# A change to a kernel

A Trainium2 kernel in raw Bass. Each change is traced through the code before it is run; then its result is given, and at the end why.

## The inputs

From the reference program:

~~~python
D_MODEL = 1024
BATCH = 1
SEQ = 512
DEPTH = 1
GRID_W = 64
N_MEM = 256
EPS = 1e-6
Q_BLOCK = 128
NA_HEADS = 8
NA_HEAD_DIM = 64
NA_WIN_R = 8
NA_WIN_C = 16
MLA_HEADS = 8
MLA_NOPE = 64
MLA_ROPE = 32
MLA_V = 64
MLA_Q_RANK = 384
MLA_KV_RANK = 256
ROPE_BASE = 10000.0
MEM_HEADS = 4
MEM_HEAD_DIM = 128
N_EXPERTS = 16
EC_FACTOR = 2
EXPERT_FF = 1024
NA_W = NA_HEADS * NA_HEAD_DIM
MLA_W = MLA_HEADS * MLA_V
MEM_W = MEM_HEADS * MEM_HEAD_DIM
N_BRANCH = 3
IN_SIZES = [NA_W, NA_W, NA_W, MLA_Q_RANK, MLA_KV_RANK, MLA_ROPE, MEM_W, N_BRANCH * D_MODEL]
IN_COLS = int(sum(IN_SIZES))
IN_SPLITS = [int(v) for v in np.cumsum(IN_SIZES)[:-1]]
kernel_name = 'hybrid_na_mla_mem_ec_block'
_drawn_inputs = setup_inputs
def setup_inputs(seed: int = 0) -> dict:
    key = jax.random.key(seed)
    ks = jax.random.split(key, 24)
    L = DEPTH
    nrm = lambda k, shape: jax.random.normal(k, shape, jnp.float32)
    w = lambda k, shape, fan_in: nrm(k, shape) * (fan_in ** -0.5)
    gain = lambda k, shape: 1.0 + 0.05 * nrm(k, shape)
    return {
        'x': nrm(ks[0], (BATCH, SEQ, D_MODEL)),
        'mem': nrm(ks[1], (BATCH, N_MEM, D_MODEL)),
        'g_mix': gain(ks[2], (L, D_MODEL)),
        'w_in': w(ks[3], (L, D_MODEL, IN_COLS), D_MODEL),
        'na_rpb': 0.1 * nrm(ks[4], (L, NA_HEADS, 2 * NA_WIN_R - 1, 2 * NA_WIN_C - 1)),
        'mla_q_norm': gain(ks[5], (L, MLA_Q_RANK)),
        'w_mla_uq': w(ks[6], (L, MLA_Q_RANK, MLA_HEADS * (MLA_NOPE + MLA_ROPE)), MLA_Q_RANK),
        'mla_kv_norm': gain(ks[7], (L, MLA_KV_RANK)),
        'w_mla_ukv': w(ks[8], (L, MLA_KV_RANK, MLA_HEADS * (MLA_NOPE + MLA_V)), MLA_KV_RANK),
        'g_mem': gain(ks[9], (L, D_MODEL)),
        'w_mem_kv': w(ks[10], (L, D_MODEL, 2 * MEM_W), D_MODEL),
        'w_o_na': w(ks[11], (L, NA_W, D_MODEL), NA_W),
        'w_o_mla': w(ks[12], (L, MLA_W, D_MODEL), MLA_W),
        'w_o_mem': w(ks[13], (L, MEM_W, D_MODEL), MEM_W),
        'w_out': w(ks[14], (L, D_MODEL, D_MODEL), D_MODEL),
        'g_ffn': gain(ks[15], (L, D_MODEL)),
        'w_router': w(ks[16], (L, D_MODEL, N_EXPERTS), D_MODEL),
        'b_router': 0.01 * nrm(ks[17], (L, N_EXPERTS)),
        'w_gate': w(ks[18], (L, N_EXPERTS, D_MODEL, EXPERT_FF), D_MODEL),
        'w_up': w(ks[19], (L, N_EXPERTS, D_MODEL, EXPERT_FF), D_MODEL),
        'w_down': w(ks[20], (L, N_EXPERTS, EXPERT_FF, D_MODEL), EXPERT_FF),
        'g_final': gain(ks[21], (D_MODEL,)),
    }
def setup_inputs(seed=0):
    import zlib
    import numpy as np
    out = dict(_drawn_inputs(seed))
    spreads = {}
    factors = {'g_mix': 3.988,
     'na_rpb': 4.811,
     'mla_q_norm': 8.0,
     'mla_kv_norm': 8.0,
     'g_mem': 7.014,
     'b_router': 64.0,
     'g_ffn': 8.0}
    for name, (base, spread) in spreads.items():
        noise = np.random.default_rng([zlib.crc32(name.encode()), seed]).standard_normal(out[name].shape)
        drawn = base * np.exp(spread * noise) if base else spread * noise
        out[name] = __import__('jax').numpy.asarray(drawn.astype(out[name].dtype))
    for name, factor in factors.items():
        out[name] = (out[name] * factor).astype(out[name].dtype)
    return out
~~~

## The kernel

This version passes the check below. Parts that the changes do not touch are left out, as marked.

~~~python
from contextlib import ExitStack
import numpy as np
import concourse.bass as bass
from concourse import mybir
F32 = mybir.dt.float32
F32R = mybir.dt.float32r
U32 = mybir.dt.uint32
ACT = mybir.ActivationFunctionType
ALU = mybir.AluOpType
AX = mybir.AxisListType
P = 128
D = 1024
S = 512
GRID_W = 64
ROWS = S // GRID_W
N_MEM = 256
EPS = 1e-6
NA_HEADS, NA_DIM = 8, 64
WIN_R, WIN_C = 8, 16
MLA_HEADS, NOPE, ROPE, MLA_V = 8, 64, 32, 64
Q_RANK, KV_RANK = 384, 256
ROPE_BASE = 10000.0
MEM_HEADS, MEM_DIM = 4, 128
N_EXP, FF = 16, 1024
CAP = 2 * S // N_EXP
NA_W = NA_HEADS * NA_DIM
MEM_W = MEM_HEADS * MEM_DIM
MLA_QK = NOPE + ROPE
KB = D // P
TB = S // P
MB = N_MEM // P
PAIRS = N_EXP // 2
HALF = D // 2
C_Q, C_K, C_V = 0, NA_W, 2 * NA_W
C_CQ = 3 * NA_W
C_CKV = C_CQ + Q_RANK
C_KR = C_CKV + KV_RANK
C_QM = C_KR + ROPE
C_GATE = C_QM + MEM_W
MASKED = -1.0e30
QUARTERS = 4
NORM_PARTS = 4
LOWEST = -3.0e38
G_MIX, G_MEM, G_Q, G_KV, G_FFN = 0, KB, 2 * KB, 2 * KB + 3, 2 * KB + 5
GAIN_ROWS = 3 * KB + 5
COLS_PER_TILE = P // ROWS
RPB_R, RPB_C = 2 * WIN_R - 1, 2 * WIN_C - 1
TOEP_U = 3 * COLS_PER_TILE
RPB_PITCH, RPB_PAD = 64, 16
RPB_BUF = ROWS * NA_HEADS * ROWS * RPB_PITCH
SLOT_FIRST, SLOT_PREV, SLOT_MID, SLOT_NEXT, SLOT_LAST = range(5)
SLOTS = [(SLOT_FIRST, 0, True, False), (SLOT_PREV, -1, True, False), (SLOT_MID, 0, True, True),
         (SLOT_NEXT, 1, False, True), (SLOT_LAST, 0, False, True)]
def key_tiles(qb):
    return list(range(max(qb - 1, 0), min(qb + 1, TB - 1) + 1))
def table_slots(qb):
    if qb == 0:
        return SLOT_FIRST, SLOT_NEXT - SLOT_FIRST, 2
    if qb == TB - 1:
        return SLOT_PREV, SLOT_LAST - SLOT_PREV, 2
    return SLOT_PREV, 1, 3
def plan():
    jobs, steps = [], []
    def job(src, c0, n, kb):
        jobs.append((src, c0, n, kb))
        return len(jobs) - 1
    def tile(kind, args, j=None):
        steps.append(("tile", kind, args, j, 0))
    def pieces(kind, args, j, n_k, n):
        cuts = list(range(0, n_k, n))
        return ([[("part", kind, args, j, k, k + n)] for k in cuts[:-1]]
                + [[("tile", kind, args, j, cuts[-1])]])
    def weave(phase, numbers, fillers):
        n = 0
        for i, u in enumerate(numbers):
            steps.append(("unit", u, phase))
            end = len(fillers) * (i + 1) // len(numbers)
            for f in fillers[n:end]:
                steps.extend(f)
            n = end
            steps.append(("turn", u, phase))
# ... lines 82 to 109 left out
    woven = []
# ... lines 111 to 119 left out
        woven[-1].append(("end", j))
    behind = 4 * 4
    woven.insert(behind, [("tile", "ssq", ("q",), None, 0)])
    for n in range(7):
        woven[behind + 2 + n].append(("norm", "q", n))
    weave(0, range(na, mem), woven)
    woven = []
    j = job("in", C_CKV, 256, KB)
    for i in range(2):
        woven += pieces("ckv", (i, i), j, KB, 2)
    woven[-1].append(("end", j))
    woven.insert(2, [("rope_load",)])
    woven += [[], [("tile", "ssq", ("kv",), None, 0)], [("norm", "kv", n) for n in range(2)],
              [("norm", "kv", n) for n in range(2, 6)], []]
    weave(0, range(mem, mla + DRAIN), woven)
    j = job("in", C_KR - NOPE, MLA_QK, KB)
    steps.append(("latent", 0, 5))
    tile("kpe", (), j)
    steps.append(("rotate_key",))
    steps.append(("end", j))
    for c in range(2):
        j = job("uq", 4 * MLA_QK * c, 4 * MLA_QK, Q_RANK // P)
        if c == 0:
            j_kv = job("ukv", 0, 1024, KV_RANK // P)
            for i in range(4):
                tile("uq", (i, i), j)
                tile("uk", (i,), j_kv)
            steps.append(("end", j))
    for i in (4, 5):
        tile("uk", (i,), j_kv)
    for i in range(4, 8):
        tile("uq", (i, i - 4), j)
        if i < 6:
            tile("uk", (i + 2,), j_kv)
    woven = [[("tile", "vmla", (t,), j_kv, 0)] for t in range(TB)]
    woven[-1] += [("end", j_kv), ("end", j)]
    weave(1, range(mla, mla + COPY_LAG), woven)
    weave(1, range(mla + COPY_LAG, len(UNITS) + DRAIN), [])
    for n, (br, wo) in enumerate(((0, "o_na"), (2, "o_mem"), (1, "o_mla"))):
        for half in range(2):
            j = job(wo, 512 * half, 512, 4)
            for i in range(4):
                tile("o", (br, i), j)
            steps.append(("end", j))
            for c in range(2):
                j = job("in", C_GATE + br * D + 512 * half + 256 * c, 256, KB)
# ... lines 166 to 186 left out
    for n, st in enumerate(steps):
# ... lines 188 to 196 left out
        if queued and (st[0] == "latent" or st[0] in ("tile", "part") and st[3] == queued[0][1]):
# ... lines 198 to 202 left out
    steps = ordered
    return jobs, steps
def units_of(branch):
    if branch == "mem":
        return [(branch, g, qb, None) for g in range(2) for qb in range(TB)]
    return [(branch, g, qb, hp) for g in range(4) for qb in range(TB) for hp in range(2)]
UNITS, FIRST_UNIT, GROUPS = [], {}, []
# ... lines 210 to 214 left out
NORM_LAG, TURN_LAG, COPY_LAG, VALUE_LAG, OUT_LAG = 1, 2, 3, 4, 5
DRAIN = OUT_LAG
PHASES = [(0, FIRST_UNIT["mla"]), (FIRST_UNIT["mla"], len(UNITS))]
def unit_at(step, lag=0):
    _, i, phase = step
    first, end = PHASES[phase]
    return i - lag if first <= i - lag < end else None
def group_ending(step, lag):
    u = unit_at(step, lag)
    return next((n for n, g in enumerate(GROUPS) if u is not None and g[3] - 1 == u), None)
def copier(u):
    return int(u % 4 == 3)
def copies_until(u, which):
    return sum(copier(v) == which for v in range(u))
def group_of(u):
    return next(n for n, g in enumerate(GROUPS) if g[2] <= u < g[3])
def width_of(branch, qb):
    return P * len(key_tiles(qb)) if branch == "na" else S
def build(nc, ins, out):
    jobs, steps = plan()
    n_jobs = len(jobs)
    acc_of, part_acc, y_acc, bank_of = {}, {}, {}, {}
# ... lines 237 to 239 left out
    for n, st in enumerate(steps):
        if st[0] in ("tile", "part"):
# ... lines 242 to 269 left out
    def uses_until(b, n):
        return sum(bank_of[a] == b for a in range(n))
    acc_at = {}
    for n, st in enumerate(steps):
# ... lines 274 to 277 left out
    n_phase = [y_acc[5] + 2, y_acc[9] + 1]
    with ExitStack() as ctx:
        base = -(-nc.sbuf_base // 64) * 64
        def at(name, shape, off, dt=F32):
            return nc.alloc_sbuf_tensor_at(name, shape, dt, offset=base + off)
        K = 1024
# ... lines 284 to 332 left out
        h_tok = at("h_tok", [P, TB, D], 0)
# ... lines 334 to 339 left out
        R = 176 * K
# ... lines 341 to 350 left out
        down_w = [at(f"down_w{c}", [P, 4, D], off * K) for c, off in enumerate((160, 32))]
# ... lines 352 to 358 left out
        one_hot = at("one_hot", [P, S], 196 * K, F32R)
# ... lines 360 to 363 left out
        SM = 206 * K
# ... lines 365 to 375 left out
        bank = [ctx.enter_context(nc.psum_tensor(f"bank{i}", [P, 512], F32)) for i in range(8)]
        ACC, SC, TR = bank[0:3], bank[3:6], bank[6:8]
        rpb_rows = nc.dram_tensor("rpb_rows", (ROWS, NA_HEADS * ROWS, RPB_PITCH), F32, kind="Internal").ap()
        hn_rows = nc.dram_tensor("hn_rows", (S, D), F32, kind="Internal").ap()
        def sem(name):
            return ctx.enter_context(nc.semaphore(name))
# ... lines 382 to 384 left out
        rope_in, bias_in, resid_in, route_in = (sem(x) for x in ("rope_in", "bias_in", "resid_in", "route_in"))
# ... lines 386 to 390 left out
        acc_done = sem("acc_done")
# ... lines 392 to 394 left out
        latent_ready, rope_ready, kpe_spread = sem("latent_ready"), sem("rope_ready"), sem("kpe_spread")
        score_done, max_done, exp_done, p_ready, t_done = (sem(x) for x in ("score_done", "max_done", "exp_done", "p_ready", "t_done"))
        pt_done = [sem("pt_done_act"), sem("pt_done_dve")]
        silu_ready, gate_used, merged_hi, merged_lo = sem("silu_ready"), sem("gate_used"), sem("merged_hi"), sem("merged_lo")
        dve_seq = sem("dve_seq")
        hsq_done, hsum_ready, hroot_done, hr_ready, hr_stored = (sem(x) for x in ("hsq_done", "hsum_ready", "hroot_done", "hr_ready", "hr_stored"))
        hnt_ps, hnt_ready, routed, tok_ready = sem("hnt_ps"), sem("hnt_ready"), sem("routed"), sem("tok_ready")
        logit_ready, logit_tok, soft_in, soft_exp, aff_ready, aff_ps, top_ready, top_ps, slots_ready = (
            sem(x) for x in ("logit_ready", "logit_tok", "soft_in", "soft_exp", "aff_ready", "aff_ps", "top_ready", "top_ps", "slots_ready"))
        xs_in, xs_tr, xs_t_ready = sem("xs_in"), sem("xs_tr"), sem("xs_t_ready")
        gu_in = [[sem(f"gu_in{i}{c}") for c in range(4)] for i in range(2)]
        down_in = [sem(f"down_in{c}") for c in range(2)]
        chunk_used = sem("chunk_used")
        gate_mm, up_mm, sig_ready, hid_ready, hid_tr, hid_t_ready, down_mm, y_hi_ready, y_ready, hot_ready, comb_ps, summed = (
            sem(x) for x in ("gate_mm", "up_mm", "sig_ready", "hid_ready", "hid_tr", "hid_t_ready", "down_mm", "y_hi_ready", "y_ready",
                             "hot_ready", "comb_ps", "summed"))
        fin_g_in, fin_sq, fin_root, fin_inv, fin_ready, out_done = (sem(x) for x in ("fin_g_in", "fin_sq", "fin_root", "fin_inv", "fin_ready", "out_done"))
        w_src = {"in": ins["w_in"][0], "mem_kv": ins["w_mem_kv"][0], "uq": ins["w_mla_uq"][0],
                 "ukv": ins["w_mla_ukv"][0], "o_na": ins["w_o_na"][0], "o_mla": ins["w_o_mla"][0],
                 "o_mem": ins["w_o_mem"][0], "out": ins["w_out"][0]}
        grid = "(r c) d -> c r d"
        x_dram = ins["x"][0].rearrange(grid, r=ROWS)
        out_dram = out[0].rearrange(grid, r=ROWS)
        def job_shape(j):
            return jobs[j][3], jobs[j][2]
        def w_view(t, j):
            kb, n = job_shape(j)
            return t[:, 0:kb * n].rearrange("p (k n) -> p k n", k=kb)
        def wait_read(eng, n):
            for b in range(3):
                if uses_until(b, n) > 0:
                    eng.wait_ge(acc_free[b], uses_until(b, n))
        def wait_tile_read(eng, a):
            eng.wait_ge(acc_free[bank_of[a]], use_of[a] + 1)
        def wait_acc_bank(eng, a):
            if use_of[a] > 0:
                eng.wait_ge(acc_free[bank_of[a]], use_of[a])
        def quarters(j, q, end):
            n = jobs[j][2] * jobs[j][3] // QUARTERS
            return slice(n * q, n * end)
        def y_part(parts, br, g, hp):
            return parts[{"na": 0, "mla": 1, "mem": 2}[br], 2 * g + hp if br == "mem" else g]
        def probs_out(eng, u, which):
# ... lines 438 to 441 left out
            if u == first and GROUPS[g][:2] == ("mla", 0):
                eng.wait_ge(acc_done, acc_at["vmla", TB - 1] + 1)
            elif u == first and g >= 2:
                eng.wait_ge(acc_done, y_acc[g - 2] + (2 if GROUPS[g - 2][0] == "mem" else 1))
            buf = probs_t[g % 2]
            cols = slice(P * qb, P * qb + P)
            if br == "mem":
                dst = buf[:, :, 0:2, cols]
                src = TR[u % 2][:].rearrange("p (a b n) -> p a b n", a=2, b=2)
            else:
                nk = width_of(br, qb) // P
                dst = buf[:, hp, 0:nk, cols]
                src = TR[u % 2][:, 0:nk * P].rearrange("p (b n) -> p b n", b=nk)
            if which == 0:
                eng.activation(dst, src, ACT.Copy).then_inc(pt_done[0], 1)
            else:
                eng.tensor_copy(dst, src).then_inc(pt_done[1], 1)
        def tok_banks(t):
            return (bank[2], bank[3]) if t % 2 == 0 else (bank[6], bank[7])
        block = ctx.enter_context(nc.Block())
        @block.sync
        def _(sp):
            def load_job(j):
                src, c0, n, kb = jobs[j]
                if j >= 2:
                    sp.wait_ge(w_lo_ready, QUARTERS * (j - 1))
                sp.dma_start(w_view(w_raw[j % 2], j),
                             w_src[src][:, c0:c0 + n].rearrange("(k p) n -> p k n", p=P)).then_inc(raw_in[j % 2], 16)
            for m in range(MB):
                sp.dma_start(mem_tok[:, m, :], ins["mem"][0, P * m:P * m + P, :]).then_inc(mem_in[m], 16)
            load_job(0)
            for row, name, n in ((G_MIX, "g_mix", KB), (G_MEM, "g_mem", KB), (G_Q, "mla_q_norm", 3),
                                 (G_KV, "mla_kv_norm", 2), (G_FFN, "g_ffn", KB)):
                sp.dma_start(gain_rows[row:row + n, :], ins[name][0].rearrange("(k p) -> k p", p=P)).then_inc(gains_in, 16)
            for t in range(TB):
                sp.dma_start(x_tok[:, t, :], x_dram[COLS_PER_TILE * t:COLS_PER_TILE * (t + 1)]).then_inc(x_in[t], 16)
            load_job(1)
            sp.wait_ge(rpb_zeroed, 16)
            for r in range(ROWS):
                src = bass.AP(tensor=ins["na_rpb"].tensor, offset=(WIN_R - 1 - r) * RPB_C,
                              ap=[[RPB_R * RPB_C, NA_HEADS], [RPB_C, ROWS], [1, RPB_C]])
                sp.dma_start(rpb_rows[r, :, RPB_PAD:RPB_PAD + RPB_C].rearrange("(h k) n -> h k n", h=NA_HEADS), src).then_inc(rpb_in, 16)
            load_job(2)
            sp.wait_ge(rpb_in, 16 * ROWS)
            for c in range(COLS_PER_TILE):
                src = bass.AP(tensor=rpb_rows.tensor, offset=RPB_PAD - 1 - c,
                              ap=[[NA_HEADS * ROWS * RPB_PITCH, ROWS], [RPB_PITCH, NA_HEADS * ROWS], [1, TOEP_U]])
                sp.dma_start(toep[ROWS * c:ROWS * (c + 1)].rearrange("p h k u -> p (h k) u"), src).then_inc(toep_in, 16)
                if c == COLS_PER_TILE // 2 - 1:
                    load_job(3)
            sp.dma_start(route_b[:], ins["b_router"][0].partition_broadcast(P)).then_inc(bias_in, 16)
            out_job = next(j for j in range(n_jobs) if jobs[j][0] == "out")
            for j in range(4, n_jobs):
                if j == out_job + 2:
                    sp.wait_ge(acc_done, last_gate + 1)
                    sp.wait_ge(gate_used, 3 * KB)
                    for t in range(TB):
                        sp.dma_start(h_tok[:, t, :], x_dram[COLS_PER_TILE * t:COLS_PER_TILE * (t + 1)]).then_inc(resid_in, 16)
                    sp.dma_start(route_w[:], ins["w_router"][0].rearrange("(k p) e -> p k e", p=P)).then_inc(route_in, 16)
                load_job(j)
            def load_gate_up(e, i, c):
                src = ins[("w_gate", "w_up")[c // 2]][0, e, (c % 2) * 512:(c % 2 + 1) * 512, :]
                sp.dma_start(gu_w[i][c][:], src.rearrange("(k p) n -> p k n", p=P)).then_inc(gu_in[i][c], 16)
            def load_down(e, c):
                src = ins["w_down"][0, e, c * 512:(c + 1) * 512, :]
                sp.dma_start(down_w[c][:], src.rearrange("(k p) n -> p k n", p=P)).then_inc(down_in[c], 16)
            sp.wait_ge(merged_lo, KB)
            for c in range(4):
                load_gate_up(0, 0, c)
            load_down(0, 0)
            load_gate_up(1, 1, 0)
            sp.wait_ge(acc_done, n_acc)
            for t in range(TB):
                sp.wait_ge(hr_ready, t + 1)
# ... lines 516 to 521 left out
            def next_gate_up(j, i, m):
                sp.wait_ge(chunk_used, 6 * j + (3 * i - 5 + m))
                load_gate_up(2 * j + i, i, 2 * m)
                sp.wait_ge((gate_mm, up_mm)[m], 2 * j + (i - 1))
                load_gate_up(2 * j + i, i, 2 * m + 1)
            def next_down(j, i):
                sp.wait_ge(chunk_used, 6 * j + 3 * i)
                load_down(2 * j + i, 0)
                sp.wait_ge(down_mm, 2 * j + i)
                load_down(2 * j + i, 1)
            next_gate_up(1, 0, 0)
            next_gate_up(1, 0, 1)
            next_down(0, 1)
            next_gate_up(1, 1, 0)
            next_gate_up(1, 1, 1)
            next_down(1, 0)
            with sp.Fori(2, PAIRS) as j:
                next_gate_up(j, 0, 0)
                next_down(j - 1, 1)
                next_gate_up(j, 0, 1)
                next_down(j, 0)
                next_gate_up(j, 1, 0)
                next_gate_up(j, 1, 1)
            next_down(PAIRS - 1, 1)
            sp.wait_ge(xs_tr, PAIRS)
            sp.dma_start(fin_g[:], ins["g_final"].partition_broadcast(P)).then_inc(fin_g_in, 16)
            for t in range(TB):
                sp.wait_ge(fin_ready, t + 1)
                sp.dma_start(out_dram[COLS_PER_TILE * t:COLS_PER_TILE * (t + 1)], h_tok[:, t, :]).then_inc(out_done, 16)
            sp.wait_ge(out_done, 16 * TB)
        @block.gpsimd
        def _(pool):
            pool.memset(rpb_zeros[:], 0.0).then_inc(zeros_ready, 1)
            pool.memset(ones[:], 1.0).then_inc(const_ready, 1)
            pool.memset(eps_col[:], EPS).then_inc(const_ready, 1)
            pool.memset(ident[:], 0.0).then_inc(pool_seq, 1)
# ... lines 558 to 581 left out
            pool.wait_ge(exp_done, FIRST_UNIT["mla"])
            pool.wait_ge(acc_done, n_phase[0])
            for h in range(MLA_HEADS):
                pool.tensor_copy(k_mla[NOPE:MLA_QK, h, :], k_pe[NOPE:MLA_QK, :]).then_inc(kpe_spread, 1)
            pool.wait_ge(gate_used, 3 * KB)
            pool.iota(tok_int[:], pattern=[[1, S]], base=0, channel_multiplier=0).then_inc(pool_seq, 1)
# ... lines 588 to 597 left out
        def _(act):
            def split_hi(j, q, end):
                if q == 0:
                    act.wait_ge(raw_in[j % 2], 16 * (j // 2 + 1))
                    if j >= 2:
                        act.wait_ge(acc_done, job_end[j - 2])
                part = quarters(j, q, end)
                act.activation(w_hi[j % 2][:, part], w_raw[j % 2][:, part], ACT.Copy).then_inc(w_hi_ready, end - q)
            def root_table(n):
                act.activation(stat[:, 61 + n:62 + n], eps_col[:], ACT.Sqrt)
            def rms(which):
                tok, loaded, s0, cnt = (mem_tok, mem_in, 0, MB) if which == "mem" else (x_tok, x_in, MB, TB)
                for t in range(cnt):
                    act.wait_ge(loaded[t], 16)
                    if s0 + t > 0:
                        act.wait_ge(sumsq_done, s0 + t)
                    act.activation(junk[:], tok[:, t, :], ACT.Square, accum_out=stat[:, s0 + t:s0 + t + 1]).then_inc(sumsq_done, 1)
                act.wait_ge(sumsq_done, s0 + cnt)
                act.activation(stat[:, 8 + s0:8 + s0 + cnt], stat[:, s0:s0 + cnt], ACT.Sqrt, scale=1.0 / D, bias=eps_col[:]).then_inc(root_done, 1)
# ... lines 617 to 622 left out
            for n, st in enumerate(steps):
                if st[0] == "split":
                    split_hi(*st[1:])
                    continue
                if st[0] == "rms":
                    rms(st[1])
                    continue
                if st[0] == "rope_load":
                    act.wait_ge(max_done, FIRST_UNIT["mem"])
                    act.dma_start(rope_cs[NOPE:MLA_QK, 0, :], ins["rope_cos"]).then_inc(rope_in, 16)
                    act.dma_start(rope_cs[NOPE:MLA_QK, 1, :], ins["rope_sin"]).then_inc(rope_in, 16)
                    continue
                if st[0] == "latent":
                    act.wait_ge(latent_ready, 5)
                    act.wait_ge(acc_done, n_phase[0])
                    for i in range(st[1], st[2]):
                        dst, src = (cq_hi[:, i, :], c_q[:, i, :]) if i < 3 else (ckv_hi[:, i - 3, :], c_kv[:, i - 3, :])
                        act.activation(dst, src, ACT.Copy).then_inc(latent_hi, 1)
                    continue
                if st[0] in ("turn", "route", "part", "rotate_key", "norm"):
                    continue
                if st[0] == "turn_h":
                    kb = st[1]
                    act.wait_ge(hnt_ps, kb + 1)
                    if kb >= 2:
                        act.wait_ge(routed, kb - 1)
                    act.activation(hn_t[kb % 2][:], TR[kb % 2][:], ACT.Copy, scale=gain_t[:, G_FFN + kb:G_FFN + kb + 1]).then_inc(hnt_ready, 1)
                    continue
                if st[0] == "unit":
# ... lines 652 to 672 left out
                    if g is not None:
                        br = GROUPS[g][0]
                        for hp in range(2 if br == "mem" else 1):
                            a = y_acc[g] + hp
                            act.wait_ge(acc_done, a + 1)
                            act.activation(y_part(y_hi, br, GROUPS[g][1], hp)[:], ACC[bank_of[a]][:], ACT.Copy).then_inc(hi_done, 1)
                            n_hi += 1
# ... lines 680 to 692 left out
                if (kind, args) == ("uk", (0,)):
                    act.wait_ge(acc_done, n_phase[0])
                if (kind, args) == ("vmla", (0,)):
                    wait_read(act, acc_at["uq", MLA_HEADS - 1, 3] + 1)
                act.wait_ge(acc_done, a + 1)
                if kind in ("memT", "nT"):
                    kb, = args
# ... lines 700 to 720 left out
                elif kind in ("cq", "ckv"):
                    i = args[0]
                    if kind == "ckv":
                        act.wait_ge(acc_done, acc_at["ssq", "q"] + 1)
                    act.activation(square[i][:], ps[:], ACT.Square).then_inc(sq_ready, 1)
                    dst = c_q if kind == "cq" else c_kv
# ... lines 727 to 732 left out
                elif kind == "kpe":
                    act.activation(k_pe[NOPE:MLA_QK, :], ps[NOPE:MLA_QK, :], ACT.Copy, scale=MLA_QK ** -0.5).then_inc(acc_free[bank_of[a]], 1)
                elif kind == "uq":
                    act.activation(q_mla[0:NOPE, args[0], :], ps[0:NOPE, :], ACT.Copy).then_inc(hi_done, 1)
                    n_hi += 1
                elif kind == "uk":
                    act.activation(k_mla[0:NOPE, args[0], :], ps[0:NOPE, :], ACT.Copy, scale=MLA_QK ** -0.5).then_inc(acc_free[bank_of[a]], 1)
                elif kind == "vmla":
                    act.activation(v_mla[:, args[0], :], ps[:], ACT.Copy).then_inc(acc_free[bank_of[a]], 1)
# ... lines 742 to 761 left out
            act.wait_ge(routed, KB)
            act.activation(logit_t[:], bank[3][0:N_EXP, :], ACT.Copy).then_inc(logit_ready, 1)
            act.wait_ge(soft_in, 1)
            act.activation(aff[:], aff[:], ACT.Exp).then_inc(soft_exp, 1)
            with act.Fori(0, PAIRS) as j:
                for i in range(2):
                    e = 2 * j + i
                    act.wait_ge(gate_mm, e + 1)
                    act.activation(silu_s[:], bank[0][:], ACT.Sigmoid).then_inc(sig_ready, 1)
                    act.wait_ge(hid_tr, e + 1)
                    act.activation(hidden_t[:], bank[5][:].rearrange("p (c n) -> p c n", c=4), ACT.Copy).then_inc(hid_t_ready, 1)
                    act.wait_ge(down_mm, e + 1)
                    act.activation(ye_hi[:], bank[4][:], ACT.Copy, scale=slot_gain[:, bass.ds(e, 1)]).then_inc(y_hi_ready, 1)
            root_table(2)
            for t in range(TB):
                act.wait_ge(summed, 2 * TB * (N_EXP - 1) + 2 * (t + 1))
                act.activation(junk_b[:], h_tok[:, t, :], ACT.Square, accum_out=stat[:, 32 + t:33 + t]).then_inc(fin_sq, 1)
                act.wait_ge(fin_sq, t + 1)
                act.activation(stat[:, 36 + t:37 + t], stat[:, 32 + t:33 + t], ACT.Sqrt, scale=1.0 / D, bias=eps_col[:]).then_inc(fin_root, 1)
        @block.tensor
        def _(pe):
# ... lines 783 to 785 left out
            def passes(n_k, ps, lhs, rhs, k0=0, end=None):
                for k in range(k0, n_k if end is None else end):
                    (l_hi, l_lo), (r_hi, r_lo) = lhs(k), rhs(k)
                    pe.matmul(ps, l_hi, r_hi, start=(k == 0), stop=False)
                    pe.matmul(ps, l_hi, r_lo, start=False, stop=False)
                    last = pe.matmul(ps, l_lo, r_hi, start=False, stop=(k == n_k - 1))
                if end is None:
                    last.then_inc(acc_done, 1)
# ... lines 794 to 811 left out
            def turn(u):
                pe.wait_ge(p_ready, u + 1)
                if u >= 2:
                    pe.wait_ge(pt_done[copier(u - 2)], copies_until(u - 1, copier(u - 2)))
                for j in range(width_of(UNITS[u][0], UNITS[u][2]) // P):
                    last = pe.transpose(TR[u % 2][:, P * j:P * j + P], probs[u % 3][:, P * j:P * j + P], ident[:])
                last.then_inc(t_done, 1)
            def values(u):
# ... lines 820 to 827 left out
                if br == "mem":
                    for hp in range(2):
                        wait_acc_bank(pe, a + hp)
                        for m in range(MB):
                            last = pe.matmul(ACC[bank_of[a + hp]][:], v_mem[:, m, P * (2 * g + hp):P * (2 * g + hp) + P], buf[:, hp, m, :],
                                             start=(m == 0), stop=(m == MB - 1))
                        last.then_inc(acc_done, 1)
                    return
                if qb == 0:
# ... lines 837 to 846 left out
                if qb == TB - 1:
                    last.then_inc(acc_done, 1)
            for n, st in enumerate(steps):
                if st[0] in ("split", "rms", "latent", "rotate_key", "norm", "rope_load"):
# ... lines 851 to 860 left out
                if st[0] == "route":
                    kb = st[1]
                    pe.wait_ge(route_in, 16)
                    pe.wait_ge(hnt_ready, kb + 1)
                    pe.matmul(bank[3][0:N_EXP, :], route_w[:, kb, :], hn_t[kb % 2][:], start=(kb == 0), stop=(kb == KB - 1)).then_inc(routed, 1)
                    continue
                if st[0] == "unit":
                    u = unit_at(st)
                    if u is not None:
# ... lines 870 to 876 left out
                        if u >= FIRST_UNIT["mla"] and u == GROUPS[group_of(u)][2]:
                            h = 2 * UNITS[u][1] + 1
                            wait_read(pe, max(acc_at["uq", h, h % 4], acc_at["uk", h]) + 1)
                        scores(u)
                    continue
# ... lines 882 to 898 left out
                def w_cols(c0, c):
                    return lambda k: (wh[:, k, c0:c0 + c], wl[:, k, c0:c0 + c])
                if kind in ("memT", "nT"):
# ... lines 902 to 904 left out
                    for t in range(cnt):
                        last = pe.transpose(ps[:, P * t:P * t + P], tok[:, t, P * kb:P * kb + P], ident[:])
                    last.then_inc(acc_done, 1)
                    continue
                if kind == "ssq":
                    cnt = 3 if args[0] == "q" else 2
                    pe.wait_ge(sq_ready, 3 if args[0] == "q" else 5)
                    for i in range(cnt):
                        last = pe.matmul(ps[:], ones[:], square[i][:], start=(i == 0), stop=(i == cnt - 1))
                    last.then_inc(acc_done, 1)
                    continue
                nt = lambda k: (nt_hi[:, k, :], nt_lo[:, k, :])
# ... lines 917 to 966 left out
            last.then_inc(aff_ps, 1)
            pe.wait_ge(top_ready, 2)
            pe.transpose(bank[3][:, 0:N_EXP], top_v[:], ident[0:N_EXP, 0:N_EXP])
            pe.transpose(bank[3][:, N_EXP:2 * N_EXP], top_f[:], ident[0:N_EXP, 0:N_EXP]).then_inc(top_ps, 1)
            def turn_rows():
                for kb in range(KB):
                    last = pe.transpose(bank[6 + kb // 4][:, P * (kb % 4):P * (kb % 4) + P], xs_cur[:, P * kb:P * kb + P], ident[:])
                last.then_inc(xs_tr, 1)
            def send(e, tiles):
                for t in tiles:
                    if t == 0:
                        pe.wait_ge(y_ready, e + 1)
                    if t >= 2:
                        pe.wait_ge(summed, 2 * TB * e + 2 * (t - 1))
                    for hf in range(2):
                        rows = slice(CAP * hf, CAP * hf + CAP)
                        for part, y in enumerate((ye_hi, ye_lo)):
                            last = pe.matmul(tok_banks(t)[hf][:], one_hot[rows, P * t:P * t + P], y[rows, :],
                                             start=(part == 0), stop=(part == 1))
                    last.then_inc(comb_ps, 1)
            def pair(j, first=False, more=True):
                pe.wait_ge(xs_t_ready, j + 1)
                for i in range(2):
                    e = 2 * j + i
                    rows = slice(CAP * i, CAP * i + CAP)
                    before = not (first and i == 0)
                    for m in range(2):
                        for c in range(2):
                            pe.wait_ge(gu_in[i][2 * m + c], 16 * (j + 1))
                            for k in range(4):
                                for hf in range(2):
                                    last = pe.matmul(bank[m][CAP * hf:CAP * hf + CAP, :], xs_t[:, 4 * c + k, rows],
                                                     gu_w[i][2 * m + c][:, k, HALF * hf:HALF * hf + HALF],
                                                     start=(c == 0 and k == 0), stop=(c == 1 and k == 3))
                            if c == 0:
                                last.then_inc(chunk_used, 1)
                            if before and m == 1 and c == 0:
                                send(e - 1, (2, 3))
                        last.then_inc((gate_mm, up_mm)[m], 1)
                        if before and m == 0:
                            send(e - 1, (0, 1))
                    pe.wait_ge(hid_ready, e + 1)
                    for c in range(4):
                        last = pe.transpose(bank[5][:, P * c:P * c + P], hidden[:, P * c:P * c + P], ident[:])
                    last.then_inc(hid_tr, 1)
                    if i == 1 and more:
                        pe.wait_ge(xs_in, 16 * (j + 2))
                        turn_rows()
                    pe.wait_ge(hid_t_ready, e + 1)
                    for c in range(2):
                        pe.wait_ge(down_in[c], 16 * (e + 1))
                        for k in range(4):
                            for hf in range(2):
                                last = pe.matmul(bank[4][CAP * hf:CAP * hf + CAP, :], hidden_t[:, k, CAP * c:CAP * c + CAP],
                                                 down_w[c][:, k, HALF * hf:HALF * hf + HALF],
                                                 start=(c == 0 and k == 0), stop=(c == 1 and k == 3))
                        if c == 0:
                            last.then_inc(chunk_used, 1)
                    last.then_inc(down_mm, 1)
            pe.wait_ge(xs_in, 16)
            turn_rows()
            pair(0, first=True)
            with pe.Fori(1, PAIRS - 1) as j:
                pair(j)
            pair(PAIRS - 1, more=False)
            send(N_EXP - 1, range(TB))
        @block.vector
        def _(dve):
            chain = [0]
            def link(ins_):
                chain[0] += 1
                ins_.then_inc(dve_seq, 1)
                dve.wait_ge(dve_seq, chain[0])
            def split_lo(j, q, end):
                dve.wait_ge(w_hi_ready, QUARTERS * j + end)
                part = quarters(j, q, end)
                dve.tensor_tensor(w_lo[j % 2][:, part], w_raw[j % 2][:, part],
                                  w_hi[j % 2][:, part].bitcast(F32), ALU.subtract).then_inc(w_lo_ready, end - q)
            def inverse(r):
                link(dve.reciprocal(r, r))
# ... lines 1047 to 1049 left out
            def scale_rows(which):
                tok, s0, cnt = (mem_tok, 0, MB) if which == "mem" else (x_tok, MB, TB)
                dve.wait_ge(root_done, 1 if which == "mem" else 2)
                inverse(stat[:, 8 + s0:8 + s0 + cnt])
                for t in range(cnt):
                    dve.tensor_scalar(tok[:, t, :], tok[:, t, :], stat[:, 8 + s0 + t:9 + s0 + t], None, ALU.mult).then_inc(xn_ready, 1)
            n_hi = n_gate = 0
            def minus_hi(dst, ps, hi):
                return dve.tensor_tensor(dst, ps, hi.bitcast(F32), ALU.subtract)
            def norm(which, n):
                a = acc_at["ssq", which]
                dve.wait_ge(acc_free[bank_of[a]], use_of[a] + 1)
                if n < NORM_PARTS:
                    w = S // NORM_PARTS
                    cols = slice(w * n, w * n + w)
                    link(dve.reciprocal(rms_root[:, cols], rms_root[:, cols]))
                    return
                c, g0 = (c_q, G_Q) if which == "q" else (c_kv, G_KV)
                i = n - NORM_PARTS
                dve.scalar_tensor_tensor(c[:, i, :], c[:, i, :], gain_t[:, g0 + i:g0 + i + 1], rms_root[:],
                                         ALU.mult, ALU.mult).then_inc(latent_ready, 1)
            def rotate(dst, src, cos, sin):
                swap = [16 * (q // 16) + (q % 16 + 8) % 16 for q in range(32)]
                rows = slice(NOPE, MLA_QK)
                link(dve.stream_shuffle(rope_b[rows, :], src, swap))
                link(dve.tensor_tensor(rope_b[rows, :], rope_b[rows, :], sin, ALU.mult))
                link(dve.tensor_tensor(rope_a[rows, :], src, cos, ALU.mult))
                return dve.tensor_tensor(dst, rope_a[rows, :], rope_b[rows, :], ALU.add)
            for n, st in enumerate(steps):
# ... lines 1079 to 1085 left out
                    continue
                if st[0] == "latent":
                    for i in range(st[1], st[2]):
                        dve.wait_ge(latent_hi, i + 1)
                        dst, hi, src = ((cq_lo, cq_hi, c_q), (ckv_lo, ckv_hi, c_kv))[i // 3]
                        k = i % 3
                        dve.tensor_tensor(dst[:, k, :], src[:, k, :], hi[:, k, :].bitcast(F32), ALU.subtract).then_inc(latent_ready, 1)
                    continue
                if st[0] == "norm":
                    norm(*st[1:])
                    continue
                if st[0] == "rotate_key":
                    dve.wait_ge(rope_in, 32)
                    dve.wait_ge(acc_free[bank_of[acc_at["kpe",]]], use_of[acc_at["kpe",]] + 1)
                    rotate(k_pe[NOPE:MLA_QK, :], k_pe[NOPE:MLA_QK, :], rope_cs[NOPE:MLA_QK, 0, :], rope_cs[NOPE:MLA_QK, 1, :]).then_inc(rope_ready, 1)
                    dve.wait_ge(rope_ready, 1)
                    continue
                if st[0] == "unit":
                    u = unit_at(st, COPY_LAG)
                    if u is not None and copier(u) == 1:
                        probs_out(dve, u, 1)
                    u = unit_at(st)
                    if u is not None:
                        br, g, qb, hp = UNITS[u]
                        dve.wait_ge(score_done, u + 1)
# ... lines 1111 to 1145 left out
                ps = ACC[bank_of[a]]
                if kind in ("memT", "nT"):
                    kb, = args
                    n_hi += 1
                    dve.wait_ge(hi_done, n_hi)
                    if kind == "memT":
                        dst, src, hi, g0 = memt_lo[:, kb, :], ps[:, 0:N_MEM], memt_hi[:, kb, :], G_MEM
                    else:
                        dst, src, hi, g0 = nt_lo[:, kb, :], ps[:], nt_hi[:, kb, :], G_MIX
                    dve.scalar_tensor_tensor(dst, src, gain_t[:, g0 + kb:g0 + kb + 1], hi.bitcast(F32),
                                             ALU.mult, ALU.subtract).then_inc(acc_free[bank_of[a]], 1)
                elif kind == "uq":
                    n_hi += 1
                    dve.wait_ge(hi_done, n_hi)
                    rotate(q_mla[NOPE:MLA_QK, args[0], :], ps[NOPE:MLA_QK, :], rope_cs[NOPE:MLA_QK, 0, :],
                           rope_cs[NOPE:MLA_QK, 1, :]).then_inc(acc_free[bank_of[a]], 1)
                    dve.wait_ge(acc_free[bank_of[a]], use_of[a] + 1)
                elif kind == "gate":
                    br_n, d, _ = args
                    i = n_gate % 4
                    dve.wait_ge(acc_free[bank_of[a]], use_of[a] + 1)
                    if br_n == 0:
                        dve.tensor_tensor(merged[:, d, :], branch_o[i][:], gate_s[n_gate % 2][:], ALU.mult).then_inc(gate_used, 1)
                    else:
                        link(dve.tensor_tensor(branch_o[i][:], branch_o[i][:], gate_s[n_gate % 2][:], ALU.mult))
                        dve.tensor_tensor(merged[:, d, :], merged[:, d, :], branch_o[i][:], ALU.add).then_inc(gate_used, 1)
                    n_gate += 1
                    dve.wait_ge(gate_used, n_gate)
# ... lines 1174 to 1176 left out
                elif kind == "out":
                    t, c = args
                    dve.wait_ge(acc_done, a + 1)
                    dve.wait_ge(resid_in, 16 * TB)
                    cols = slice(256 * c, 256 * c + 256)
                    dve.tensor_tensor(h_tok[:, t, cols], ps[:, 0:256], h_tok[:, t, cols], ALU.add).then_inc(acc_free[bank_of[a]], 1)
            dve.wait_ge(hsq_done, 4 * TB)
            dve.tensor_reduce(stat[:, 16:16 + TB], h_part[:], AX.X, ALU.add).then_inc(hsum_ready, 1)
            dve.wait_ge(hroot_done, 1)
            inverse(stat[:, 20:20 + TB])
            for t in range(TB):
                dve.tensor_scalar(hr_tok[:, t, :], h_tok[:, t, :], stat[:, 20 + t:21 + t], None, ALU.mult).then_inc(hr_ready, 1)
            dve.wait_ge(bias_in, 16)
            dve.wait_ge(logit_tok, 1)
# ... lines 1191 to 1194 left out
            link(dve.tensor_reduce(row_stat[:, 0, :], aff[:], AX.X, ALU.max))
            dve.tensor_tensor(aff[:], aff[:], row_stat[:, 0, :].unsqueeze(2).broadcast_to([P, TB, N_EXP]), ALU.subtract).then_inc(soft_in, 1)
            dve.wait_ge(soft_exp, 1)
            link(dve.tensor_reduce(row_stat[:, 1, :], aff[:], AX.X, ALU.add))
            link(dve.reciprocal(row_stat[:, 2, :], row_stat[:, 1, :]))
            dve.tensor_tensor(aff[:], aff[:], row_stat[:, 2, :].unsqueeze(2).broadcast_to([P, TB, N_EXP]), ALU.mult).then_inc(aff_ready, 1)
            dve.wait_ge(aff_ps, 1)
            for r in range(CAP // 8):
# ... lines 1203 to 1216 left out
            dve.tensor_copy(slot_gain[:], bank[3][:, 0:N_EXP])
            link(dve.tensor_copy(slot_id[:], bank[3][:, N_EXP:2 * N_EXP]))
            def gained_rows():
                for b in range(2):
                    g4 = gain_t[:, G_FFN + 4 * b:G_FFN + 4 * b + 4].unsqueeze(2).broadcast_to([P, 4, P])
                    last = dve.tensor_tensor(xs_t[:, 4 * b:4 * b + 4, :], bank[6 + b][:].rearrange("p (k n) -> p k n", k=4), g4, ALU.mult)
                last.then_inc(xs_t_ready, 1)
            def add_rows(e):
                for t in range(TB):
                    dve.wait_ge(comb_ps, TB * e + (t + 1))
                    for hf in range(2):
                        cols = slice(HALF * hf, HALF * hf + HALF)
                        dve.tensor_tensor(h_tok[:, t, cols], tok_banks(t)[hf][:], h_tok[:, t, cols], ALU.add).then_inc(summed, 1)
            def pair(j, first=False, more=True):
                for i in range(2):
                    e = 2 * j + i
                    dve.wait_ge(sig_ready, e + 1)
                    dve.tensor_tensor(hidden[:], silu_s[:], bank[0][:], ALU.mult).then_inc(silu_ready, 1)
                    if not (first and i == 0):
                        add_rows(e - 1)
                    dve.wait_ge(silu_ready, e + 1)
                    dve.wait_ge(up_mm, e + 1)
                    dve.tensor_tensor(hidden[:], hidden[:], bank[1][:], ALU.mult).then_inc(hid_ready, 1)
                    dve.tensor_scalar(one_hot[:], tok_row[:], slot_id[:, bass.ds(e, 1)], None, ALU.is_equal).then_inc(hot_ready, 1)
                    if i == 1 and more:
                        dve.wait_ge(xs_tr, j + 2)
                        gained_rows()
                    dve.wait_ge(y_hi_ready, e + 1)
                    dve.scalar_tensor_tensor(ye_lo[:], bank[4][:], slot_gain[:, bass.ds(e, 1)], ye_hi[:].bitcast(F32),
                                             ALU.mult, ALU.subtract).then_inc(y_ready, 1)
# ... lines 1247 to 1255 left out
            for t in range(TB):
                dve.wait_ge(fin_root, t + 1)
                link(dve.reciprocal(stat[:, 40 + t:41 + t], stat[:, 36 + t:37 + t]))
                dve.scalar_tensor_tensor(h_tok[:, t, :], h_tok[:, t, :], stat[:, 40 + t:41 + t], fin_g[:], ALU.mult, ALU.mult).then_inc(fin_ready, 1)
INPUTS = ["x", "mem", "g_mix", "w_in", "na_rpb", "mla_q_norm", "w_mla_uq", "mla_kv_norm", "w_mla_ukv", "g_mem",
          "w_mem_kv", "w_o_na", "w_o_mla", "w_o_mem", "w_out", "g_ffn", "w_router", "b_router", "w_gate", "w_up",
# ... lines 1262 to 1275 left out
def kernel(**inputs):
# ... lines 1277 to 1282 left out
    for name, a in given.items():
        arrays[f"in_{name}"] = a
        aps[name] = nc.dram_tensor(f"in_{name}", a.shape, mybir.dt.from_np(a.dtype), kind="ExternalInput").ap()
    out = nc.dram_tensor("out", (1, S, D), F32, kind="ExternalOutput").ap()
# ... lines 1287 to 1289 left out
~~~

## The check

Each version is built for the chip and then run in the instruction-level simulator with its race detector on. The run must end, and the outputs must be finite and agree with the reference within bounds. A version can fail by a data race, a semaphore race, a deadlock, NaN or inf, wrong values, a read of memory that it has not written, or a refusal by the build. The simulator fills memory that was never written with NaN and refuses most reads of bytes that still belong to an earlier tile. The race detector takes semaphore waits and drains, with what follows from them, as order. Queue order serves between TensorE's matmuls and transposes, except in the row-tile case below; on another engine it does not order a compute instruction's write after an earlier compute instruction's read, whatever the distance. It also counts as data races, when nothing orders them, two engines on one PSUM bank and 32-partition quadrant, reads included; two matmuls from different row tiles of one tiling mode into one bank and quadrant; and two Pool instructions in which different Q7 cores both read or both write the same 16 partitions, the cores being counted from each operand's start partition. A wait on an engine's compute instruction covers its earlier compute instructions. Most reads of SBUF or PSUM bytes last written under another tensor's name are refused, padding included.

## Change 1, to the kernel above

~~~diff
--- before.py
+++ after.py
@@ -129,11 +129,11 @@
         woven += pieces("ckv", (i, i), j, KB, 2)
     woven[-1].append(("end", j))
     woven.insert(2, [("rope_load",)])
-    woven += [[], [("tile", "ssq", ("kv",), None, 0)], [("norm", "kv", n) for n in range(2)],
-              [("norm", "kv", n) for n in range(2, 6)], []]
+    norms = [("norm", "kv", n) for n in range(NORM_PARTS + 2)]
+    woven += [[("tile", "ssq", ("kv",), None, 0)], norms[:1], norms[1:3], norms[3:] + [("latent", 0, 3)]]
     weave(0, range(mem, mla + DRAIN), woven)
     j = job("in", C_KR - NOPE, MLA_QK, KB)
-    steps.append(("latent", 0, 5))
+    steps.append(("latent", 3, 5))
     tile("kpe", (), j)
     steps.append(("rotate_key",))
     steps.append(("end", j))
@@ -149,8 +149,8 @@
         tile("uk", (i,), j_kv)
     for i in range(4, 8):
         tile("uq", (i, i - 4), j)
-        if i < 6:
-            tile("uk", (i + 2,), j_kv)
+        if i in (5, 7):
+            tile("uk", (6 + i // 7,), j_kv)
     woven = [[("tile", "vmla", (t,), j_kv, 0)] for t in range(TB)]
     woven[-1] += [("end", j_kv), ("end", j)]
     weave(1, range(mla, mla + COPY_LAG), woven)
@@ -456,7 +456,9 @@
                 eng.activation(dst, src, ACT.Copy).then_inc(pt_done[0], 1)
             else:
                 eng.tensor_copy(dst, src).then_inc(pt_done[1], 1)
-        def tok_banks(t):
+        def tok_banks(e, t):
+            if isinstance(e, int) and e == N_EXP - 1 and t >= 2:
+                return (bank[0], bank[1]) if t == 2 else (bank[5], bank[4])
             return (bank[2], bank[3]) if t % 2 == 0 else (bank[6], bank[7])
         block = ctx.enter_context(nc.Block())
         @block.sync
@@ -542,7 +544,12 @@
                 next_down(j, 0)
                 next_gate_up(j, 1, 0)
                 next_gate_up(j, 1, 1)
-            next_down(PAIRS - 1, 1)
+            sp.wait_ge(chunk_used, 3 * (N_EXP - 1))
+            load_down(N_EXP - 1, 0)
+            sp.wait_ge(down_mm, N_EXP - 1)
+            src = ins["w_down"][0, N_EXP - 1, 512:1024, :].rearrange("(k p) n -> p k n", p=P)
+            for half in (slice(0, 2), slice(2, 4)):
+                sp.dma_start(down_w[1][:, half], src[:, half]).then_inc(down_in[1], 16)
             sp.wait_ge(xs_tr, PAIRS)
             sp.dma_start(fin_g[:], ins["g_final"].partition_broadcast(P)).then_inc(fin_g_in, 16)
             for t in range(TB):
@@ -634,7 +641,7 @@
                     continue
                 if st[0] == "latent":
                     act.wait_ge(latent_ready, 5)
-                    act.wait_ge(acc_done, n_phase[0])
+                    act.wait_ge(acc_done, n_phase[0] if st[2] == 5 else y_acc[4] + 2)
                     for i in range(st[1], st[2]):
                         dst, src = (cq_hi[:, i, :], c_q[:, i, :]) if i < 3 else (ckv_hi[:, i - 3, :], c_kv[:, i - 3, :])
                         act.activation(dst, src, ACT.Copy).then_inc(latent_hi, 1)
@@ -976,12 +983,12 @@
                 for t in tiles:
                     if t == 0:
                         pe.wait_ge(y_ready, e + 1)
-                    if t >= 2:
+                    if t >= 2 and tok_banks(e, t) == tok_banks(e, t - 2):
                         pe.wait_ge(summed, 2 * TB * e + 2 * (t - 1))
                     for hf in range(2):
                         rows = slice(CAP * hf, CAP * hf + CAP)
                         for part, y in enumerate((ye_hi, ye_lo)):
-                            last = pe.matmul(tok_banks(t)[hf][:], one_hot[rows, P * t:P * t + P], y[rows, :],
+                            last = pe.matmul(tok_banks(e, t)[hf][:], one_hot[rows, P * t:P * t + P], y[rows, :],
                                              start=(part == 0), stop=(part == 1))
                     last.then_inc(comb_ps, 1)
             def pair(j, first=False, more=True):
@@ -1016,6 +1023,8 @@
                     for c in range(2):
                         pe.wait_ge(down_in[c], 16 * (e + 1))
                         for k in range(4):
+                            if not more and (i, c, k) == (1, 1, 2):
+                                pe.wait_ge(down_in[c], 16 * (e + 2))
                             for hf in range(2):
                                 last = pe.matmul(bank[4][CAP * hf:CAP * hf + CAP, :], hidden_t[:, k, CAP * c:CAP * c + CAP],
                                                  down_w[c][:, k, HALF * hf:HALF * hf + HALF],
@@ -1226,7 +1235,7 @@
                     dve.wait_ge(comb_ps, TB * e + (t + 1))
                     for hf in range(2):
                         cols = slice(HALF * hf, HALF * hf + HALF)
-                        dve.tensor_tensor(h_tok[:, t, cols], tok_banks(t)[hf][:], h_tok[:, t, cols], ALU.add).then_inc(summed, 1)
+                        dve.tensor_tensor(h_tok[:, t, cols], tok_banks(e, t)[hf][:], h_tok[:, t, cols], ALU.add).then_inc(summed, 1)
             def pair(j, first=False, more=True):
                 for i in range(2):
                     e = 2 * j + i
~~~

### Trace

1. The diff, hunk by hunk.
 - plan(), latent part: the kv norms are regrouped over the fillers, `("latent", 0, 3)` joins the last filler, and `("latent", 3, 5)` stays after the weave. Touches c_kv, rms_root, cq_hi, cq_lo, `latent_ready`, `latent_hi`.
 - plan(), uk part: `uk` 6 and 7 move later among the `uq` tiles. Touches accumulator numbering and banks.
 - `tok_banks(e, t)`: the last expert's t = 2, 3 go to banks (0, 1) and (5, 4).
 - sync: the last expert's second down chunk becomes two DMAs, each adding 16 to `down_in[1]`.
 - scalar: the latent wait depends on `st[2]`.
 - tensor, send: the `summed` wait is conditional on equal banks; the matmuls use the new banks.
 - tensor, pair: an extra wait on `down_in[c]` at (i, c, k) = (1, 1, 2) when `not more`.
 - vector: `add_rows` passes e.

2. Latent placement. The numbers run from mem to mla+5: 8 + 5 = 13 steps, that is units 32 to 44. The fillers are 8 ckv pieces, `rope_load` and 4 new entries: 13, so one per step. ssq lands at step 41, norm 0 at 42, norms 1 and 2 at 43, and norms 3, 4, 5 with the latent at 44. Earlier there were 14 fillers, and the latent came directly after ("turn", 44, 0). With TURN_LAG 2 that turn would concern unit 42, which is outside phase 0. The move therefore passes no real phase-0 turn.

3. Question: can ACT wait for `latent_ready` 5 and never get it? On DVE the three q norms and the two kv multiplies (n = 4, 5) precede the latent step, which gives 5. DVE's latent then waits `latent_hi` i+1, which ACT supplies. Over both latent steps the DVE increments remain 5 norms followed by latents 0 to 4. No cycle appears.

4. Question: does the weaker wait `y_acc[4] + 2` expose bytes under cq_hi? The SBUF offsets and the exact lag lines are left out. The printed group code, `act.wait_ge(acc_done, a + 1)` with `a = y_acc[g] + hp`, runs in a unit step. With DRAIN = OUT_LAG = 5, step 44 is where unit 39, the end of group 5, would be handled. If that is the lag used, ACT has already waited to y_acc[5]+2 before this latent. The printed lines show no fault here.

5. The uk order. For i = 5, `6 + 5 // 7` = 6; for i = 7, 7. The sequence is uk4, uk5, uq4, uq5, uk6, uq6, uq7, uk7. Every head is still produced once and before `("end", j_kv)`. Scores of a group wait on `max(acc_at["uq", h, h % 4], acc_at["uk", h]) + 1`; for h = 7 that maximum is now uk7. The vmla(0) write on ACT waits for reads through uq7 and for its own `acc_done`, which covers all earlier PE work including uk7. `hi_done` counts only uq here, so n_hi agrees on both engines.

6. Banks of the last send, e = 15, called as an int. t = 2 writes banks 0 and 1. Bank 0 was read by ACT's sigmoid, then by DVE into `silu_ready`; bank 1 was read by the multiply that raises `hid_ready`. PE waited `hid_ready` 16, which covers all of these. t = 3 writes banks 5 and 4. Bank 5's ACT reader raised `hid_t_ready` 16, which PE waited on. Bank 4 was read by ACT (`y_hi_ready`), then by DVE (`y_ready`), and `send` waits `y_ready` 16 at t = 0. Row tiles: half 0 goes to banks 0 and 5, half 1 to banks 1 and 4, so no bank gets both. Inside Fori, e is not an int and the old banks remain; identical tuples keep the old `summed` wait. For e = 15, dropping that wait is harmless because the banks differ. `add_rows` uses the same function; its final call is in left-out lines.

7. The down load. Old call: `next_down(7, 1)` waits chunk_used 45, then down_mm 15. New: `3 * (N_EXP - 1)` = 45 and 15, so the overwrites of both buffers stay guarded. Slices 0:2 and 2:4 give [128, 2, 1024] on both sides, so the shapes agree.

8. Counts on `down_in[1]`. Experts 0 to 14 give 15 × 16 = 240. The two halves bring 256, then 272. In pair(7), e = 15, PE does `pe.wait_ge(down_in[c], 16 * (e + 1))` = 256 before k = 0, 1, then `16 * (e + 2)` = 272 before k = 2, 3. The final total is reached, so nothing hangs.

9. Question: does 256 mean the first half has landed? The two `sp.dma_start` calls are back to back with no wait between them, so both are in flight on one semaphore. The Trainium skill's DMA page says a DMA runs on up to 16 engines, which finish independently. It says completion is not FIFO per issuing engine, and that a wait for the first DMA's count can be met by the second one's early completions. For instance, 10 increments from the first half and 6 from the second reach 256 while six engines of the first half have not landed. The wait at 256 can thus be met by different increments.

10. Is there a closing line? PE has no other wait between `down_in[1]` and the k = 0 matmul on `down_w[1][:, 0, ...]`. Printed cases with several DMAs in flight together on one semaphore wait for the total (`rope_in` 32, `resid_in` 16·TB, `rpb_in` 16·ROWS), while x and mem loads have one semaphore per tile. Only the wait at 272 is a total here; 256 is an intermediate value. Nothing closes it.

11. Weighing. The latent, uk and bank edits show no fault in the printed lines. The intermediate wait on a semaphore shared by two DMAs in flight is ambiguous by structure, on every run. It also leaves the k = 0, 1 reads unordered with the first half's writes, but the ambiguous wait comes ahead of those reads. The forecast is a semaphore race on `down_in[1]` at 256, with a data race on `down_w[1]` as its consequence.

Verdict before the run: it fails with a semaphore race (chance of passing: 8 in 100).

### Result

The version failed with a semaphore race.

~~~text
SemaphoreRace: PE (I-5603) waits for semaphore $181 down_in1 >= 256, which can be met by SP (I-432) (incremented it to 256) and also by SP (I-433) (incremented it to 272): on hardware the wait may pass after either.
~~~

## Trying a fix

Steps 8 to 10 found this: PE's wait for $181 `down_in1` at 256 can be met through SP I-432, the first half (to 256), or I-433, the second (to 272). Each half in flight needs its own semaphore; raising the first wait to 272 would undo the split.

~~~diff
--- before.py
+++ after.py
@@ -404,5 +404,5 @@
         xs_in, xs_tr, xs_t_ready = sem("xs_in"), sem("xs_tr"), sem("xs_t_ready")
         gu_in = [[sem(f"gu_in{i}{c}") for c in range(4)] for i in range(2)]
-        down_in = [sem(f"down_in{c}") for c in range(2)]
+        down_in = [sem(f"down_in{c}") for c in range(3)]
         chunk_used = sem("chunk_used")
         gate_mm, up_mm, sig_ready, hid_ready, hid_tr, hid_t_ready, down_mm, y_hi_ready, y_ready, hot_ready, comb_ps, summed = (
@@ -549,6 +549,6 @@
             sp.wait_ge(down_mm, N_EXP - 1)
             src = ins["w_down"][0, N_EXP - 1, 512:1024, :].rearrange("(k p) n -> p k n", p=P)
-            for half in (slice(0, 2), slice(2, 4)):
-                sp.dma_start(down_w[1][:, half], src[:, half]).then_inc(down_in[1], 16)
+            for n, half in enumerate((slice(0, 2), slice(2, 4))):
+                sp.dma_start(down_w[1][:, half], src[:, half]).then_inc(down_in[1 + n], 16)
             sp.wait_ge(xs_tr, PAIRS)
             sp.dma_start(fin_g[:], ins["g_final"].partition_broadcast(P)).then_inc(fin_g_in, 16)
@@ -1025,5 +1025,5 @@
                         for k in range(4):
                             if not more and (i, c, k) == (1, 1, 2):
-                                pe.wait_ge(down_in[c], 16 * (e + 2))
+                                pe.wait_ge(down_in[2], 16)
                             for hf in range(2):
                                 last = pe.matmul(bank[4][CAP * hf:CAP * hf + CAP, :], hidden_t[:, k, CAP * c:CAP * c + CAP],
~~~

`down_in[1]` now ends at 256, raised last by the first half alone, and `down_in[2]` gets 16 from the second half before k = 2 reads it. Every other user indexes `down_in` with 0 or 1. One more semaphore is taken, likely within the limit. The remaining risk is a hidden race from the earlier latent writes, whose buffer offsets are left out, or from the new banks; steps 4 and 6 make both less likely. Chance of passing: 83 in 100.

The patched version passed the check.

The pass confirms separate counts: `down_in[1]` reaches 256 through the first half alone, and `down_in[2]` reaches 16 through the second. The patch cures the fault, keeps both DMAs in flight and the late wait before k = 2, and costs one semaphore. The printed lines show no other place to mend. The latent, `uk` and bank edits passed only together with it, so no run tested them alone, and the patched version was not run on a chip.

## Why change 1 failed

The rule that decides is that a wait at a count must not be reachable through a different DMA in flight on the same semaphore. The Trainium skill's DMA page gives the ground: up to 16 engines finish independently. Before the change, one load per expert, issued after `down_mm` of the previous expert, protected this wait. The kernel could go wrong on a chip too: that page reports stale data observed on trn2 in one test program with this pattern.

The trace in hindsight. Steps 8 to 10 decided it and they hold; step 9's example, 10 increments from one half and 6 from the other, is sound.

Step 4 rested on left-out lines for the lag and the SBUF offsets, and step 6 left the final `add_rows` call open. The patched version passed with both in place, though no run tested either alone.

To carry over. When two DMAs can be in flight on one semaphore, as when one load is split into two issued back to back, check that no wait sits at an intermediate count of it. Give each part that is waited on separately its own semaphore, or issue the second only after a wait for the first one's full count.
